# A change to a kernel

A Trainium2 kernel in raw Bass. Each change is traced through the code before it is run; then its result is given, and at the end why.

## The inputs

From the reference program:

~~~python
D_MODEL = 1024
BATCH = 1
SEQ = 512
DEPTH = 2
CHUNK = 128
SGU_GROUPS = 8
SGU_WIDTH = D_MODEL
SGU_GROUP_DIM = SGU_WIDTH // SGU_GROUPS
SB_HEADS = 8
SB_HEAD_DIM = 128
SB_WIDTH = SB_HEADS * SB_HEAD_DIM
Q_BLOCK = 128
D_FF = 4 * D_MODEL
CONV_WIDTH = 3
N_MOD = 6
EPS = 1e-6
IN_COLS = 2 * SGU_WIDTH + 3 * SB_WIDTH + 2 * D_MODEL
kernel_name = "hybrid_sgu_stickbreaking_convffn_trunk"
_drawn_inputs = setup_inputs
def setup_inputs(seed: int = 0) -> dict:
    key = jax.random.key(seed)
    ks = jax.random.split(key, 20)
    L, D = DEPTH, D_MODEL
    nrm = lambda k, shape, sc: jax.random.normal(k, shape, jnp.float32) * sc
    return {
        "x": nrm(ks[0], (BATCH, SEQ, D), 1.0),
        "c": nrm(ks[1], (BATCH, D), 1.0),
        "w_ada": nrm(ks[2], (L, D, N_MOD * D), 0.1 * D ** -0.5),
        "b_ada": nrm(ks[3], (L, N_MOD * D), 0.05),
        "g_pre_mix": 1.0 + nrm(ks[4], (L, D), 0.05),
        "g_post_mix": 1.0 + nrm(ks[5], (L, D), 0.05),
        "g_pre_ffn": 1.0 + nrm(ks[6], (L, D), 0.05),
        "g_post_ffn": 1.0 + nrm(ks[7], (L, D), 0.05),
        "w_in": nrm(ks[8], (L, D, IN_COLS), D ** -0.5),
        "g_sgu": 1.0 + nrm(ks[9], (L, SGU_WIDTH), 0.05),
        "w_spatial": nrm(ks[10], (L, SGU_GROUPS, CHUNK, CHUNK), CHUNK ** -0.5),
        "b_spatial": 1.0 + nrm(ks[11], (L, SGU_GROUPS, CHUNK), 0.1),
        "w_a_out": nrm(ks[12], (L, SGU_WIDTH, D), SGU_WIDTH ** -0.5),
        "w_b_out": nrm(ks[13], (L, SB_WIDTH, D), SB_WIDTH ** -0.5),
        "w_o": nrm(ks[14], (L, D, D), D ** -0.5),
        "w_up": nrm(ks[15], (L, D, 2 * D_FF), D ** -0.5),
        "conv_w": nrm(ks[16], (L, CONV_WIDTH, 2 * D_FF), CONV_WIDTH ** -0.5),
        "conv_b": nrm(ks[17], (L, 2 * D_FF), 0.02),
        "w_down": nrm(ks[18], (L, D_FF, D), D_FF ** -0.5),
    }
def setup_inputs(seed=0):
    import zlib
    import numpy as np
    out = dict(_drawn_inputs(seed))
    spreads = {}
    factors = {}
    for name, (base, spread) in spreads.items():
        noise = np.random.default_rng([zlib.crc32(name.encode()), seed]).standard_normal(out[name].shape)
        drawn = base * np.exp(spread * noise) if base else spread * noise
        out[name] = __import__('jax').numpy.asarray(drawn.astype(out[name].dtype))
    for name, factor in factors.items():
        out[name] = (out[name] * factor).astype(out[name].dtype)
    return out
~~~

## The kernel

This version passes the check below. Parts that the changes do not touch are left out, as marked.

~~~python
from contextlib import ExitStack
import concourse.bass as bass
from concourse import mybir
F32 = mybir.dt.float32
F32R = mybir.dt.float32r
BF16 = mybir.dt.bfloat16
ALU = mybir.AluOpType
ACT = mybir.ActivationFunctionType
P = 128
D = 1024
S = 512
DEPTH = 2
KT = D // P
NC = S // P
HEADS = 8
DFF = 4 * D
QUARTERS = 4
PAIRS = DFF // P
SCALE = float(P) ** -0.5
EPS = 1e-6
HALF = S // 2
U_V = 0
U_U = U_V + KT
U_HEAD = U_U + KT
U_GA = U_HEAD + 4 * HEADS
U_GB = U_GA + KT
U_O = U_GB + 2 * KT
U_FFN = U_O + KT
UPQ = PAIRS // QUARTERS
FQ = 2 * UPQ + KT
# ... lines 31 to 36 stand in the diff
        return k, slice(0, S)
    return 4 + k % 4, half(0 if k < 8 else 1)
C_BADA = 0
C_GPREM = 48
# ... lines 41 to 44 left out
C_CB = 88
# ... lines 46 to 49 left out
ADA_FIRST = 16
ADA_IN = MODS - ADA_FIRST
ADA_USES = ADA_IN + 1 + ADA_FIRST
def half(hf):
    return slice(hf * HALF, (hf + 1) * HALF)
def n_keys(j):
    return S - P * j
def build(nc, xT, cvec, w_stream, w_ada, cols_d, w_sp, b_sp, outT):
    with ExitStack() as ctx:
        def sb(name, shape, dt=F32):
            return ctx.enter_context(nc.sbuf_tensor(name, shape, dt))
        def sem(name):
            return ctx.enter_context(nc.semaphore(name))
        X = sb("X", [P, KT, S])
        HH, HL = sb("HH", [P, KT, S], F32R), sb("HL", [P, KT, S], F32R)
        AH, AL = sb("AH", [P, KT, S], F32R), sb("AL", [P, KT, S], F32R)
        OH, OL = sb("OH", [P, KT, S], F32R), sb("OL", [P, KT, S], F32R)
        M = sb("M", [P, KT, S])
        raw = sb("raw", [P, RAW, D])
        WH, WL = sb("WH", [P, RING, KT, P], F32R), sb("WL", [P, RING, KT, P], F32R)
        SC = sb("SC", [P, 14 * S], F32R)
        T = sb("T", [P, 5, S])
        ada = sb("ada", [P, D])
        cact = sb("cact", [P, D])
        cols = sb("cols", [P, DEPTH * COLS])
        mod = sb("mod", [P, DEPTH * MODS])
        acc = sb("acc", [P, ADA_FIRST])
        coef = sb("coef", [P, 3, KT])
# ... lines 78 to 84 stand in the diff
        mv = sb("mv", [P, NC, 2])
        rstd = sb("rstd", [P, NC])
        off = {j: sum(n_keys(i) for i in range(j)) for j in range(NC)}
        SPH = {j: SC[:, off[j]:off[j] + n_keys(j)] for j in range(NC)}
        SPL = {j: SC[:, 1280 + off[j]:1280 + off[j] + n_keys(j)] for j in range(NC)}
        ATH = {j: SPH[0] if j == 0 else SC[:, 2560 + off[j] - S:2560 + off[j] - S + n_keys(j)] for j in range(NC)}
# ... lines 91 to 95 left out
        Y_BANKS, X_BANKS = (6, 5), (7, 6)
        GA_BANKS = (0, 1, 2, 4)
        GB_BANKS = (5, 6, 7, 3)
        ps = [ctx.enter_context(nc.psum_tensor(f"ps{i}", [P, S], F32)) for i in range(8)]
        w_landed = [sem(f"w_landed{i}") for i in range(RAW)]
        w_hi, w_split, unit_done = sem("w_hi"), sem("w_split"), sem("unit_done")
        half_done = sem("half_done")
        x_landed, cols_landed, c_landed = sem("x_landed"), sem("cols_landed"), sem("c_landed")
        ada_landed, ada_used, ada_first = sem("ada_landed"), sem("ada_used"), sem("ada_first")
        ada0_landed = [sem(f"ada0_landed{i}") for i in range(3)]
        c_ready = sem("c_ready")
# ... lines 107 to 114 stand in the diff
        q_evac, k_evac, vb_evac, ao_evac = sem("q_evac"), sem("k_evac"), sem("vb_evac"), sem("ao_evac")
        q_split, k_split, vb_tr, vb_split = sem("q_split"), sem("k_split"), sem("vb_tr"), sem("vb_split")
        z_done, ln1p, sp_ready, sfx = sem("z_done"), sem("ln1p"), sem("sp_ready"), sem("sfx")
        arg_masked, attn32, attn_ready = sem("arg_masked"), sem("attn32"), sem("attn_ready")
# ... lines 119 to 127 stand in the diff
        def next_layer(l, size, k):
            return nc.s_assert_within(l * size + k + size, size, DEPTH * size - 1,
                                      skip_runtime_bounds_check_because="only where l + 1 is a layer")
        def col(l, c):
# ... lines 132 to 144 stand in the diff
                for s in range(RAW):
                    sp.wait_ge(w_split, i * RAW + (s + 1))
                    sp.dma_start(raw[:, s], w_stream[bass.ds(i * RAW + (s + RAW), 1)].rearrange("o p n -> (o p) n")
                                 ).then_inc(w_landed[s], 16)
            sp.wait_ge(x_new, (DEPTH * 2 + 1) * 2 * KT)
            sp.dma_start(outT, X[:, :, :]).then_inc(out_landed, 16)
            sp.wait_ge(out_landed, 16)
        @block.gpsimd
        def _(pool):
            nc.gpsimd.memset(ones[:, :], 1.0).then_inc(pool_consts, 1)
# ... lines 155 to 161 stand in the diff
                    pool.wait_ge(w_hi, i * RING + (s + 1))
                    nc.gpsimd.tensor_tensor(WL[:, s].rearrange("p k n -> p (k n)"), raw[:, s % RAW],
                                            WH[:, s].rearrange("p k n -> p (k n)").bitcast(F32),
                                            ALU.subtract).then_inc(w_split, 1)
        @block.scalar
        def _(act):
            def split(l, i, n):
                act.wait_ge(w_landed[n % RAW], (l * (UNITS // RAW) + i * (RING // RAW) + (n // RAW + 1)) * 16)
                act.wait_ge(unit_done, l * UNITS + i * RING + (n + 1))
                nc.scalar.activation(WH[:, n % RING].rearrange("p k n -> p (k n)"), raw[:, n % RAW],
                                     ACT.Copy).then_inc(w_hi, 1)
            def ahead(l, i, base, s):
                split(l, i, base + s + RING)
            def ready(l, i, base, s):
                act.wait_ge(unit_done, l * UNITS + i * 4 + (base + s + 1 + RING))
            def load_ada(l, j):
                act.wait_ge(ada_used, l * ADA_USES + j + 2)
                act.dma_start(ada[:, :], w_ada[bass.ds(l * MODS + (j + ADA_FIRST), 1)].rearrange("o p n -> (o p) n")
                              ).then_inc(ada_landed, 16)
            def square(n, hf, ms):
# ... lines 182 to 215 stand in the diff
                x_root(2 * l, 1)
                shifted(2 * l, 1)
                act.wait_ge(ada_used, l * ADA_USES + 1)
                act.dma_start(ada[:, :], b_sp[bass.ds(l, 1)].to_broadcast([P, D])).then_inc(bsp_landed, 16)
                act.dma_start(T[:, 3:5], w_sp[bass.ds(l, 1)].rearrange("o p n -> (o p) n").rearrange(
                    "p (a b) -> p a b", a=2)).then_inc(ws_landed, 16)
                with act.Fori(0, KT // 4) as i:
                    for s in range(4):
# ... lines 224 to 227 left out
                        nc.scalar.activation(T[:, s], ps[s][:, :], ACT.Gelu).then_inc(v_gelu, 1)
                        ahead(l, i, U_V, s)
                act.wait_ge(ln_var, l + 1)
                nc.scalar.activation(rstd[:, :], mv[:, :, 1], ACT.Sqrt, bias=eps[:, 0:1]).then_inc(ln_root, 1)
                with act.Fori(0, KT // 4) as i:
                    for s in range(4):
# ... lines 234 to 236 left out
                        nc.scalar.activation(T[:, s], ps[s][:, :], ACT.Gelu).then_inc(u_gelu, 1)
# ... lines 238 to 246 left out
                def head(h, first):
                    base = U_HEAD
                    ready(l, h, base, 0)
                    act.wait_ge(q_split, l * HEADS + h + 1)
                    nc.scalar.activation(T[:, 0], ps[0][:, :], ACT.Copy, scale=SCALE).then_inc(q_evac, 1)
# ... lines 252 to 257 left out
                    nc.scalar.activation(T[:, 1], ps[1][:, :], ACT.Copy).then_inc(k_evac, 1)
# ... lines 259 to 266 left out
                    for j in (3, 2, 1, 0):
# ... lines 268 to 278 left out
                        nc.scalar.activation(e, e, ACT.Ln, bias=1.0).then_inc(ln1p, 1)
# ... lines 280 to 303 left out
                act.sem_inc(act_stage, 1)
                with act.Fori(0, KT // 2) as i:
                    for s in range(4):
                        if s % 2 == 0:
                            ready(l, i, U_GB, s)
                            act.wait_ge(merged, l * KT + i * 2 + (s // 2 + 1))
                            nc.scalar.activation(T[:, s], ps[GB_BANKS[s]][:, :], ACT.Sigmoid).then_inc(gb_sig, 1)
                        ahead(l, i, U_GB, s)
                        load_ada(l, i * 4 + (2 * HEADS + s))
                nc.scalar.preload_act_table(ACT.Sqrt)
                act.wait_ge(merged, l * KT + (KT + 2))
# ... lines 315 to 338 stand in the diff
                def tap(l, q, i, s):
                    tile = q * UPQ + i * 2 + (s // 2 + PAIRS * (s % 2))
                    act.wait_ge(g_ready, (l * QUARTERS + q) * UPQ + i * 2 + (s // 2 + 1))
                    nc.scalar.activation(T[:, s], ps[s][:, :], ACT.Identity, scale=col(l, tile + (C_CW + 4 * PAIRS)),
                                         bias=col(l, tile + C_CB)).then_inc(tap2, 1)
                def quarter(q, last):
                    with act.Fori(0, UPQ // 2) as i:
                        for s in range(4):
# ... lines 347 to 356 left out
                            if s % 2:
                                act.wait_ge(conved, ((l * QUARTERS + q) * UPQ + i * 2) * 2 + (s + 4))
                                nc.scalar.activation(T[:, s - 1], T[:, s - 1], ACT.Gelu_apprx_tanh
                                                     ).then_inc(gelued, 1)
                    if not last:
                        for i in range(KT // 4):
                            for s in range(4):
                                ahead(l, q * (FQ // 4) + (2 * UPQ // 4 + i), U_FFN, s)
# ... lines 365 to 372 stand in the diff
                    quarter(q, False)
# ... lines 374 to 388 stand in the diff
                dve.wait_ge(unit_done, l * UNITS + i * 4 + (base + s + 1 + RING))
            def hi_lo(hi, lo, src, done):
                nc.vector.tensor_copy(hi, src)
                dve.drain()
                return nc.vector.tensor_tensor(lo, src, hi.bitcast(F32), ALU.subtract).then_inc(done, 1)
            def ada_unit(l, j):
                dve.wait_ge(ada_landed, l * MODS * 16 + (j + 1) * 16)
                nc.vector.tensor_tensor_reduce(out=ada[:, :], in0=ada[:, :], in1=cact[:, :], scale=1.0, scalar=0.0,
                                               op0=ALU.mult, op1=ALU.add, accum_out=acc[:, 0:1]).then_inc(ada_used, 1)
                dve.drain()
                nc.vector.tensor_tensor(mod[:, bass.ds(l * MODS + j + ADA_FIRST, 1)], acc[:, 0:1],
                                        col(l, j + (C_BADA + ADA_FIRST)), ALU.add)
                dve.drain()
            def modulation(sh, sc, g):
                nc.vector.tensor_copy(coef[:, 2], mod[:, bass.ds(sh, KT)])
# ... lines 404 to 414 stand in the diff
                    nc.vector.scalar_tensor_tensor(out=HL[:, m, t], in0=M[:, m, t],
# ... lines 416 to 423 stand in the diff
                    if m:
                        low(m - 1)
                low(KT - 1)
                dve.drain()
            def post_coef(l, which):
                gate, g = (GATE_F, C_GPOSTF) if which else (GATE_M, C_GPOSTM)
# ... lines 430 to 437 stand in the diff
                dve.drain()
                for m in ms:
# ... lines 440 to 455 stand in the diff
                                               accum_out=acc[:, k:k + 1]).then_inc(ada_first, 1)
            dve.drain()
# ... lines 458 to 463 stand in the diff
            dve.sem_inc(a_ready, 4)
            dve.sem_inc(q_split, 1)
            dve.sem_inc(k_split, 1)
            dve.sem_inc(o_split, 1)
# ... lines 468 to 488 stand in the diff
                with dve.Fori(0, KT // 4) as i:
                    for s in range(4):
                        dve.wait_ge(v_tr, l * KT + i * 4 + (s + 1 + 4))
                        nc.vector.tensor_copy(M_tok[:, :, bass.ds((i * 4 + s) * P, P)],
                                              ps[4 + s % 2][:, :].rearrange("p (c d) -> p c d", c=NC)
# ... lines 494 to 499 left out
                for c in range(NC):
                    ins = nc.vector.bn_aggr(mv[:, c], stats[:, c])
                ins.then_inc(ln_var, 1)
# ... lines 503 to 509 left out
                for c in range(NC):
                    src = M_tok[:, c].rearrange("p (g d) -> p g d", g=KT)
                    nc.vector.tensor_copy(AH[:, :, c * P:(c + 1) * P], src)
                dve.drain()
                for c in range(NC):
                    src = M_tok[:, c].rearrange("p (g d) -> p g d", g=KT)
# ... lines 516 to 519 left out
                dve.sem_inc(dve_stage, 1)
                with dve.Fori(0, KT // 4) as i:
                    for s in range(4):
# ... lines 523 to 526 left out
                        bias = ada[:, bass.ds(g * P, P)].unsqueeze(1).to_broadcast([P, NC, P])
# ... lines 528 to 579 left out
                dve.sem_inc(dve_stage, 1)
                with dve.Fori(0, KT // 4) as i:
                    for s in range(4):
                        m = M[:, bass.ds(i * 4 + s, 1)].rearrange("p o t -> p (o t)")
                        dve.wait_ge(ga_sig, l * KT + i * 4 + (s + 1))
                        nc.vector.tensor_tensor(m, m, T[:, s], ALU.mult).then_inc(ga_used, 1)
                dve.drain()
                with dve.Fori(0, KT // 2) as i:
                    for s in (1, 3):
# ... lines 589 to 593 left out
                        nc.vector.tensor_tensor(T[:, s - 1], T[:, s - 1],
                                                M[:, bass.ds(g, 1)].rearrange("p o t -> p (o t)"), ALU.add)
                        dve.drain()
                        hi_lo(AH[:, bass.ds(g, 1)].rearrange("p o t -> p (o t)"),
                              AL[:, bass.ds(g, 1)].rearrange("p o t -> p (o t)"), T[:, s - 1], merged)
                        ada_unit(l, i * 4 + (2 * HEADS + s - 1))
# ... lines 600 to 628 stand in the diff
                    with dve.Fori(0, UPQ // 2) as i:
                        for s in range(4):
                            tile = q * UPQ + i * 2 + (s // 2 + PAIRS * (s % 2))
                            dve.wait_ge(tap2, ((l * QUARTERS + q) * UPQ + i * 2) * 2 + (s + 1))
# ... lines 633 to 636 left out
                            nc.vector.scalar_tensor_tensor(out=T[:, s, 2:S], in0=ps[s][:, 0:S - 2],
                                                           scalar=col(l, tile + C_CW), in1=T[:, s, 2:S],
                                                           op0=ALU.mult, op1=ALU.add).then_inc(conved, 1)
                            if s % 2:
                                g = i * 2 + s // 2
                                dve.drain()
                                dve.wait_ge(gelued, (l * QUARTERS + q) * UPQ + g + 1)
# ... lines 644 to 647 left out
                            if s == 3:
                                with dve.If(l < DEPTH - 1):
                                    k = q * (UPQ // 2) + i
                                    dve.wait_ge(ada_landed, (l * MODS + k + (ADA_IN + 1)) * 16)
                                    nc.vector.tensor_tensor_reduce(
                                        out=ada[:, :], in0=ada[:, :], in1=cact[:, :], scale=1.0, scalar=0.0,
                                        op0=ALU.mult, op1=ALU.add, accum_out=acc[:, 0:1]).then_inc(ada_used, 1)
# ... lines 655 to 659 left out
                    if not last:
                        for m in range(KT):
                            n = q * (FQ // 4) + (2 * UPQ // 4 + m // 4)
                            ready(l, n, U_FFN, m % 4)
                            nc.vector.tensor_tensor(M[:, m], M[:, m], ps[4 + m % 2][:, :], ALU.add
                                                    ).then_inc(dn_added, 1)
                        dve.drain()
# ... lines 667 to 735 stand in the diff
                    pe.wait_ge(v_gelu, l * KT + i * 4 + (s + 1))
                    pe.wait_ge(v_copied, l * KT + i * 4 + (s + 1))
                    for c in range(NC):
# ... lines 739 to 755 stand in the diff
                def spatial(g):
                    if g >= 2:
                        pe.wait_ge(a_ready, l * KT + g - 1 + 4)
                    for c in range(NC):
                        last = mm3(ps[4 + g % 2][:, c * P:(c + 1) * P], AH[:, g, c * P:(c + 1) * P],
                                   AL[:, g, c * P:(c + 1) * P], WSH[:, g * P:(g + 1) * P],
                                   WSL[:, g * P:(g + 1) * P], True, True)
                    last.then_inc(f_done, 1)
# ... lines 764 to 773 left out
                def suffix(h, js):
                    for j in js:
                        pe.wait_ge(sp_ready, l * 32 + h * 4 + (NC - j))
                        for k in range(j, NC):
                            at = (k - j) * P
                            for part in (SPH[k], SPL[k]):
                                last = nc.tensor.matmul(ps[4 + j][:, at:n_keys(j)],
                                                        ntri[:, :] if k == j else nones[:, :], part, start=False,
                                                        stop=True, skip_group_check=True)
                        last.then_inc(sfx, 1)
                def values(h):
                    pe.wait_ge(o_split, l * HEADS + h + 1)
                    pe.wait_ge(vb_split, l * HEADS + h + 1 + 1)
                    for j in (3, 2, 1, 0):
                        pe.wait_ge(attn_ready, l * 32 + h * 4 + (NC - j))
                        out = ps[3][:, j * P:S]
                        vh, vl = VH[:, j * P:(j + 1) * P], VL[:, j * P:(j + 1) * P]
                        nc.tensor.matmul(out, vh, ATH[j], start=j == NC - 1, stop=False, skip_group_check=True)
                        nc.tensor.matmul(out, vh, ATL[j], start=False, stop=False, skip_group_check=True)
                        last = nc.tensor.matmul(out, vl, ATH[j], start=False, stop=j == 0, skip_group_check=True)
                    last.then_inc(av_done, 1)
# ... lines 795 to 800 left out
                def head(h, first):
# ... lines 802 to 823 left out
                    for c in range(NC):
                        last = nc.tensor.transpose(ps[2][:, c * P:(c + 1) * P], T[:, 2, c * P:(c + 1) * P],
                                                   ident[:, :])
                    last.then_inc(vb_tr, 1)
# ... lines 828 to 832 left out
                for u in range(KT):
# ... lines 834 to 842 left out
                    if u == 2:
                        values(HEADS - 1)
                pe.wait_ge(o_split, l * HEADS + HEADS + 1)
                pe.sem_inc(pe_stage, 1)
                with pe.Fori(0, KT // 2) as i:
# ... lines 848 to 895 stand in the diff
    from concourse.bass_utils import run_bass_kernel_spmd as run
    a = {k: np.asarray(v) for k, v in inputs.items()}
    L = DEPTH
    def units(w):
# ... lines 900 to 904 left out
    a_out, b_out, w_o, up = flat(a["w_a_out"]), flat(a["w_b_out"]), flat(a["w_o"]), flat(a["w_up"])
    pair = lambda *w: np.stack(w, axis=2).reshape(L, -1, P, KT * P)
    up = pair(up[:, :PAIRS], up[:, PAIRS:])
# ... lines 908 to 933 left out
~~~

## The check

Each version is built for the chip and then run in the instruction-level simulator with its race detector on. The run must end, and the outputs must be finite and agree with the reference within bounds. A version can fail by a data race, a semaphore race, a deadlock, NaN or inf, wrong values, a read of memory that it has not written, or a refusal by the build. The simulator fills memory that was never written with NaN and refuses most reads of bytes that still belong to an earlier tile. The race detector takes semaphore waits and drains, with what follows from them, as order. Queue order serves between TensorE's matmuls and transposes, except in the row-tile case below; on another engine it does not order a compute instruction's write after an earlier compute instruction's read, whatever the distance. It also counts as data races, when nothing orders them, two engines on one PSUM bank and 32-partition quadrant, reads included; two matmuls from different row tiles of one tiling mode into one bank and quadrant; and two Pool instructions in which different Q7 cores both read or both write the same 16 partitions, the cores being counted from each operand's start partition. A wait on an engine's compute instruction covers its earlier compute instructions. Most reads of SBUF or PSUM bytes last written under another tensor's name are refused, padding included.

## Change 1, to the kernel above

~~~diff
--- before.py
+++ after.py
@@ -31,6 +31,7 @@
 UNITS = U_FFN + QUARTERS * FQ
 RING = 4
 RAW = 2
+POSTED = {8: (0, 1, 2), 9: (3, 4, 5), 10: (6, 7)}
 DN_ITEMS = (QUARTERS - 1) * KT + 12
 def wo_item(k):
     if k < 4:
@@ -78,7 +79,8 @@
         eps = sb("eps", [P, 1])
         ident = sb("ident", [P, P])
         ones = sb("ones", [P, P])
-        tmp_tri = sb("tmp_tri", [P, P])
+        diag = sb("diag", [P, 2, P])
+        roots = sb("roots", [P, 2, 2])
         ntri, nones = sb("ntri", [P, P], F32R), sb("nones", [P, P], F32R)
         strict, negm = sb("strict", [P, P], BF16), sb("negm", [P, P], BF16)
         stats = sb("stats", [P, NC, 2, 6])
@@ -107,8 +109,10 @@
         bsp_landed, ws_landed = sem("bsp_landed"), sem("ws_landed")
         pool_consts, dve_consts = sem("pool_consts"), sem("dve_consts")
         ws_split = sem("ws_split")
-        xsq, xsum, xroot, xnorm, h_hi, h_ready = (sem(n) for n in ("xsq", "xsum", "xroot", "xnorm", "h_hi", "h_ready"))
-        y_sumsq, y_sum, y_root, x_new = (sem(n) for n in ("y_sumsq", "y_sum", "y_root", "x_new"))
+        xsq, xsum, xroot, x_inv, x_bc = (sem(n) for n in ("xsq", "xsum", "xroot", "x_inv", "x_bc"))
+        xnorm, h_hi, h_ready = sem("xnorm"), sem("h_hi"), sem("h_ready")
+        y_sq, y_acc, y_root, y_inv, y_bc = (sem(n) for n in ("y_sq", "y_acc", "y_root", "y_inv", "y_bc"))
+        x_new = sem("x_new")
         v_gelu, v_tr, v_copied = sem("v_gelu"), sem("v_tr"), sem("v_copied")
         ln_var, ln_root, vn_ready = sem("ln_var"), sem("ln_root"), sem("vn_ready")
         u_gelu, f_done, a_ready = sem("u_gelu"), sem("f_done"), sem("a_ready")
@@ -119,9 +123,9 @@
         av_done, o_split = sem("av_done"), sem("o_split")
         ga_sig, ga_used = sem("ga_sig"), sem("ga_used")
         gb_sig, merged = sem("gb_sig"), sem("merged")
-        wo_sq, wo_evac, wo_acc = sem("wo_sq"), sem("wo_evac"), sem("wo_acc")
+        wo_evac = sem("wo_evac")
         tap2, conved, gelued, g_ready = sem("tap2"), sem("conved"), sem("gelued"), sem("g_ready")
-        dn_added, dn_sq, dn_acc = sem("dn_added"), sem("dn_sq"), sem("dn_acc")
+        dn_added = sem("dn_added")
         out_landed = sem("out_landed")
         act_stage, dve_stage, pe_stage = sem("act_stage"), sem("dve_stage"), sem("pe_stage")
         block = ctx.enter_context(nc.Block())
@@ -132,13 +136,12 @@
             return cols[:, bass.ds(l * COLS + c, 1)]
         @block.sync
         def _(sp):
+            sp.dma_start(X[:, :, :], xT).then_inc(x_landed, 16)
             for k in range(ADA_FIRST):
                 if k >= 3:
                     sp.wait_ge(ada_first, k - 2)
                 sp.dma_start(ADA0[k % 3], w_ada[k]).then_inc(ada0_landed[k % 3], 16)
                 if k == 2:
-                    sp.dma_start(X[:, :, :], xT).then_inc(x_landed, 16)
-                if k == 8:
                     for n in range(RAW):
                         sp.dma_start(raw[:, n], w_stream[n]).then_inc(w_landed[n], 16)
             with sp.Fori(0, (DEPTH * UNITS - RAW) // RAW) as i:
@@ -155,7 +158,7 @@
             pool.wait_ge(pool_consts, 1)
             nc.gpsimd.affine_select(out=ident[:, :], in_=ones[:, :], pattern=[[-1, P]], compare_op=ALU.is_equal,
                                     fill=0.0, base=0, channel_multiplier=1)
-            nc.gpsimd.affine_select(out=tmp_tri[:, :], in_=ones[:, :], pattern=[[-1, P]], compare_op=ALU.is_ge,
+            nc.gpsimd.affine_select(out=diag[:, 0], in_=ones[:, :], pattern=[[-1, P]], compare_op=ALU.is_ge,
                                     fill=0.0, base=0, channel_multiplier=1).then_inc(pool_consts, 1)
             with pool.Fori(0, DEPTH * UNITS // RING) as i:
                 for s in range(RING):
@@ -182,34 +185,34 @@
                 for m in ms:
                     act.wait_ge(x_new, (n * 2 + hf) * KT + (m + 1))
                     nc.scalar.activation(M[:, m, half(hf)], X[:, m, half(hf)], ACT.Square).then_inc(xsq, 1)
-            def root(bank, hf, summed, rooted, count):
-                act.wait_ge(summed, count)
-                b = ps[bank][:, half(hf)]
-                nc.scalar.activation(b, b, ACT.Sqrt, bias=eps[:, 0:1], scale=1.0 / D).then_inc(rooted, 1)
+            def root(bank, hf, which, rooted):
+                nc.scalar.activation(roots[:, which], ps[bank][:, hf * HALF:hf * HALF + 2], ACT.Sqrt,
+                                     bias=eps[:, 0:1], scale=1.0 / D).then_inc(rooted, 1)
             def x_root(n, hf):
-                root(X_BANKS[hf], hf, xsum, xroot, n * 2 + (hf + 1))
+                act.wait_ge(xsum, n * 2 + (hf + 1))
+                root(X_BANKS[hf], hf, 0, xroot)
             def y_root_of(n, hf):
-                root(Y_BANKS[hf], hf, y_sum, y_root, n * 2 + (hf + 1))
-            def shifted(n, hf):
+                act.wait_ge(y_acc, n * 12 + (8 + 4 * hf + 2))
+                root(Y_BANKS[hf], hf, 1, y_root)
+            def shifted(n, hf, between=None):
                 for m in range(KT):
+                    if m == 4 and between:
+                        between()
                     act.wait_ge(xnorm, (n * 2 + hf) * KT + (m + 1))
                     nc.scalar.activation(HH[:, m, half(hf)], M[:, m, half(hf)], ACT.Identity,
                                          bias=coef[:, 2, m:m + 1]).then_inc(h_hi, 1)
-            def begin_layer(l):
-                for n in range(RING):
-                    split(l, 0, n)
-                square(2 * l, 0, range(KT))
-                x_root(2 * l, 0)
-                shifted(2 * l, 0)
             act.sem_inc(wo_evac, 2)
             act.dma_start(cact[:, :], cvec.to_broadcast([P, D])).then_inc(c_landed, 16)
             act.dma_start(cols[:, :], cols_d).then_inc(cols_landed, 16)
             act.wait_ge(c_landed, 16)
             nc.scalar.activation(cact[:, :], cact[:, :], ACT.Silu).then_inc(c_ready, 1)
+            act.wait_ge(x_landed, 16)
             act.wait_ge(dve_consts, 1)
-            act.sem_inc(act_stage, 1)
-            act.wait_ge(ada_first, ADA_FIRST)
-            begin_layer(0)
+            square(0, 0, range(KT))
+            x_root(0, 0)
+            for n in range(RING):
+                split(0, 0, n)
+            shifted(0, 0)
             act.sem_inc(act_stage, 1)
             with act.Fori(0, DEPTH) as l:
                 square(2 * l, 1, range(KT))
@@ -315,24 +318,21 @@
                 def wo_out(k):
                     u, cols_ = wo_item(k)
                     if 4 <= k < 8:
-                        act.wait_ge(half_done, l * 16 + (k + 1))
+                        act.wait_ge(half_done, l * 8 + (k - 4 + 1))
                     else:
                         ready(l, u // 4, U_O, u % 4)
-                    act.wait_ge(wo_acc, l * 12 + (k + 1))
-                    nc.scalar.activation(T[:, k % 2, cols_], ps[k % 2][:, cols_], ACT.Square).then_inc(wo_sq, 1)
+                    act.wait_ge(y_acc, l * 24 + (k + 1))
+                    nc.scalar.activation(T[:, k % 2, cols_], ps[k % 2][:, cols_], ACT.Square).then_inc(y_sq, 1)
                     nc.scalar.activation(M[:, u, cols_], ps[k % 2][:, cols_], ACT.Copy).then_inc(wo_evac, 1)
                     if not 4 <= k < 8:
                         ahead(l, u // 4, U_O, u % 4)
-                for k in range(8):
+                for k in range(12):
                     wo_out(k)
-                y_root_of(2 * l, 0)
-                for k, ms in ((8, (0,)), (9, (1, 2)), (10, (3, 4)), (11, ())):
-                    wo_out(k)
-                    square(2 * l + 1, 0, ms)
-                y_root_of(2 * l, 1)
-                square(2 * l + 1, 0, (5, 6, 7))
+                    if k == 7:
+                        y_root_of(2 * l, 0)
+                    square(2 * l + 1, 0, POSTED.get(k, ()))
                 x_root(2 * l + 1, 0)
-                shifted(2 * l + 1, 0)
+                shifted(2 * l + 1, 0, lambda: y_root_of(2 * l, 1))
                 square(2 * l + 1, 1, range(KT))
                 x_root(2 * l + 1, 1)
                 shifted(2 * l + 1, 1)
@@ -365,8 +365,8 @@
                 def dn_square(k):
                     u, cols_ = wo_item(k)
                     act.wait_ge(dn_added, l * DN_ITEMS + (DN_ITEMS - 12 + k + 1 + 2))
-                    act.wait_ge(dn_acc, l * 12 + (k + 1))
-                    nc.scalar.activation(T[:, k % 2, cols_], M[:, u, cols_], ACT.Square).then_inc(dn_sq, 1)
+                    act.wait_ge(y_acc, l * 24 + 12 + (k + 1))
+                    nc.scalar.activation(T[:, k % 2, cols_], M[:, u, cols_], ACT.Square).then_inc(y_sq, 1)
                 act.wait_ge(g_ready, l * PAIRS + 2)
                 act.sem_inc(act_stage, 1)
                 with act.Fori(0, QUARTERS - 1) as q:
@@ -374,15 +374,22 @@
                 act.wait_ge(g_ready, (l + 1) * PAIRS + 2 - UPQ)
                 quarter(QUARTERS - 1, True)
                 nc.scalar.preload_act_table(ACT.Sqrt)
-                for k in range(12):
+                for k in range(8):
                     dn_square(k)
                     if k < 4:
                         ahead(l, (QUARTERS - 1) * (FQ // 4) + 2 * UPQ // 4, U_FFN, k)
-                    if k == 8:
-                        y_root_of(2 * l + 1, 0)
-                y_root_of(2 * l + 1, 1)
+                y_root_of(2 * l + 1, 0)
                 with act.If(l < DEPTH - 1):
-                    begin_layer(l + 1)
+                    for k in range(8, 12):
+                        dn_square(k)
+                        square(2 * l + 2, 0, POSTED.get(k, ()))
+                        split(l + 1, 0, k - 8)
+                    x_root(2 * l + 2, 0)
+                    shifted(2 * l + 2, 0, lambda: y_root_of(2 * l + 1, 1))
+                with act.Else():
+                    for k in range(8, 12):
+                        dn_square(k)
+                    y_root_of(2 * l + 1, 1)
         @block.vector
         def _(dve):
             def ready(l, i, base, s):
@@ -404,11 +411,18 @@
                 nc.vector.scalar_tensor_tensor(out=coef[:, 0], in0=mod[:, bass.ds(sc, KT)], scalar=1.0,
                                                in1=cols[:, bass.ds(g, KT)], op0=ALU.add, op1=ALU.mult)
                 dve.drain()
-            def reciprocal(bank, hf, rooted, count):
+            def inverse(which, rooted, inverted, count):
                 dve.wait_ge(rooted, count)
-                nc.vector.reciprocal(ps[bank][:, half(hf)], ps[bank][:, half(hf)])
-                dve.drain()
-            def norm(n, hf):
+                nc.vector.reciprocal(roots[:, which], roots[:, which])
+                dve.drain()
+                for c in range(2):
+                    ins = nc.vector.tensor_scalar(diag[:, c], ident[:, :], roots[:, which, c:c + 1], None, ALU.mult)
+                ins.then_inc(inverted, 1)
+            def x_inverse(n, hf):
+                inverse(0, xroot, x_inv, n * 2 + (hf + 1))
+            def y_inverse(n, hf):
+                inverse(1, y_root, y_inv, n * 2 + (hf + 1))
+            def norm(n, hf, between={}):
                 t = half(hf)
                 def low(m):
                     dve.wait_ge(h_hi, (n * 2 + hf) * KT + (m + 1))
@@ -416,8 +430,10 @@
                                                    scalar=coef[:, 2, m:m + 1],
                                                    in1=HH[:, m, t].bitcast(F32), op0=ALU.add, op1=ALU.subtract
                                                    ).then_inc(h_ready, 1)
-                reciprocal(X_BANKS[hf], hf, xroot, n * 2 + (hf + 1))
+                dve.wait_ge(x_bc, n * 2 + (hf + 1))
                 for m in range(KT):
+                    if m in between:
+                        between[m]()
                     nc.vector.scalar_tensor_tensor(out=M[:, m, t], in0=X[:, m, t], scalar=coef[:, 0, m:m + 1],
                                                    in1=ps[X_BANKS[hf]][:, t], op0=ALU.mult, op1=ALU.mult
                                                    ).then_inc(xnorm, 1)
@@ -430,8 +446,9 @@
                 nc.vector.scalar_tensor_tensor(out=coef[:, 1], in0=mod[:, bass.ds(l * MODS + gate, KT)], scalar=1.0,
                                                in1=cols[:, bass.ds(l * COLS + g, KT)], op0=ALU.add, op1=ALU.mult)
                 dve.drain()
-            def post(hf, ms):
+            def post(n, hf, ms):
                 t = half(hf)
+                dve.wait_ge(y_bc, n * 2 + (hf + 1))
                 for m in ms:
                     nc.vector.scalar_tensor_tensor(out=M[:, m, t], in0=M[:, m, t], scalar=coef[:, 1, m:m + 1],
                                                    in1=ps[Y_BANKS[hf]][:, t], op0=ALU.mult, op1=ALU.mult)
@@ -440,16 +457,17 @@
                     nc.vector.tensor_tensor(X[:, m, t], X[:, m, t], M[:, m, t], ALU.add).then_inc(x_new, 1)
             dve.wait_ge(pool_consts, 2)
             nc.vector.memset(eps[:, :], EPS)
-            nc.vector.tensor_scalar(ntri[:, :], tmp_tri[:, :], -1.0, None, ALU.mult)
+            nc.vector.tensor_scalar(ntri[:, :], diag[:, 0], -1.0, None, ALU.mult)
             nc.vector.tensor_scalar(nones[:, :], ones[:, :], -1.0, None, ALU.mult)
-            nc.vector.tensor_scalar(strict[:, :], tmp_tri[:, :], -1.0, 1.0, ALU.mult, ALU.add)
-            nc.vector.tensor_scalar(negm[:, :], tmp_tri[:, :], -1e30, None, ALU.mult).then_inc(dve_consts, 1)
+            nc.vector.tensor_scalar(strict[:, :], diag[:, 0], -1.0, 1.0, ALU.mult, ALU.add)
+            nc.vector.tensor_scalar(negm[:, :], diag[:, 0], -1e30, None, ALU.mult).then_inc(dve_consts, 1)
             dve.drain()
+            dve.sem_inc(x_new, 2 * KT)
             dve.wait_ge(cols_landed, 16)
-            dve.wait_ge(x_landed, 16)
-            dve.sem_inc(x_new, 2 * KT)
             dve.wait_ge(c_ready, 1)
             for k in range(ADA_FIRST):
+                if k == 4:
+                    x_inverse(0, 0)
                 dve.wait_ge(ada0_landed[k % 3], 16 * (k // 3 + 1))
                 nc.vector.tensor_tensor_reduce(out=ADA0[k % 3], in0=ADA0[k % 3], in1=cact[:, :], scale=1.0,
                                                scalar=0.0, op0=ALU.mult, op1=ALU.add,
@@ -458,6 +476,7 @@
             nc.vector.tensor_tensor(mod[:, 0:ADA_FIRST], acc[:, :], cols[:, C_BADA:C_BADA + ADA_FIRST], ALU.add)
             dve.drain()
             modulation(SHIFT_M, SCALE_M, C_GPREM)
+            dve.wait_ge(x_landed, 16)
             norm(0, 0)
             dve.sem_inc(ada_used, 1)
             dve.sem_inc(v_copied, 2)
@@ -468,21 +487,20 @@
             dve.sem_inc(vb_split, 1)
             dve.sem_inc(ga_used, 4)
             dve.sem_inc(merged, 2)
-            dve.sem_inc(wo_acc, 2)
             dve.sem_inc(conved, 4)
             dve.sem_inc(g_ready, 2)
             dve.sem_inc(dn_added, 2)
-            dve.sem_inc(dn_acc, 2)
             with dve.Fori(0, DEPTH) as l:
                 with dve.If(l > 0):
                     for m in range(0, KT, 2):
-                        post(1, (m, m + 1))
+                        post(2 * l - 1, 1, (m, m + 1))
+                x_inverse(2 * l, 1)
                 norm(2 * l, 1)
                 dve.wait_ge(ws_landed, l * 16 + 16)
-                nc.vector.tensor_tensor(tmp_tri[:, :], strict[:, :], ident[:, :], ALU.add)
+                nc.vector.tensor_tensor(diag[:, 0], strict[:, :], ident[:, :], ALU.add)
                 dve.drain()
                 ws = T[:, 3:5].rearrange("p a b -> p (a b)").rearrange("p (g t) -> p g t", g=KT)
-                nc.vector.tensor_tensor(ws, ws, tmp_tri[:, :].unsqueeze(1).to_broadcast([P, KT, P]), ALU.mult)
+                nc.vector.tensor_tensor(ws, ws, diag[:, 0].unsqueeze(1).to_broadcast([P, KT, P]), ALU.mult)
                 dve.drain()
                 hi_lo(WSH, WSL, T[:, 3:5].rearrange("p a b -> p (a b)"), ws_split)
                 dve.drain()
@@ -600,29 +618,16 @@
                         ada_unit(l, i * 4 + (2 * HEADS + s))
                 modulation(l * MODS + SHIFT_F, l * MODS + SCALE_F, l * COLS + C_GPREF)
                 post_coef(l, 0)
-                nc.vector.memset(T[:, 2], 0.0)
-                dve.drain()
-                def add_squares(k, squared, added):
-                    _, cols_ = wo_item(k)
-                    dve.wait_ge(squared, l * 12 + (k + 1))
-                    nc.vector.tensor_tensor(T[:, 2, cols_], T[:, 2, cols_], T[:, k % 2, cols_], ALU.add
-                                            ).then_inc(added, 1)
-                    dve.drain()
-                for k in range(8):
-                    add_squares(k, wo_sq, wo_acc)
-                dve.drain().then_inc(y_sumsq, 1)
-                dve.wait_ge(wo_evac, l * 12 + 8 + 2)
-                reciprocal(Y_BANKS[0], 0, y_root, 4 * l + 1)
-                for k in range(8, 12):
-                    add_squares(k, wo_sq, wo_acc)
-                    if k == 11:
-                        dve.drain().then_inc(y_sumsq, 1)
-                    post(0, (2 * k - 16, 2 * k - 15))
-                dve.wait_ge(wo_evac, l * 12 + 12 + 2)
-                reciprocal(Y_BANKS[1], 1, y_root, 4 * l + 2)
-                norm(2 * l + 1, 0)
+                y_inverse(2 * l, 0)
+                dve.wait_ge(wo_evac, l * 12 + (8 + 2))
+                for ms in POSTED.values():
+                    post(2 * l, 0, ms)
+                x_inverse(2 * l + 1, 0)
+                norm(2 * l + 1, 0, {6: lambda: y_inverse(2 * l, 1)})
+                dve.wait_ge(wo_evac, l * 12 + (12 + 2))
                 for m in range(0, KT, 2):
-                    post(1, (m, m + 1))
+                    post(2 * l, 1, (m, m + 1))
+                x_inverse(2 * l + 1, 1)
                 norm(2 * l + 1, 1)
                 nc.vector.memset(M[:, :, :], 0.0)
                 def quarter(q, last):
@@ -667,69 +672,112 @@
                 def dn_add(k):
                     u, cols_ = wo_item(k)
                     if 4 <= k < 8:
-                        dve.wait_ge(half_done, l * 16 + (k + 9))
+                        dve.wait_ge(half_done, l * 8 + (k + 1))
                     else:
                         ready(l, (QUARTERS - 1) * (FQ // 4) + (2 * UPQ // 4 + u // 4), U_FFN, u % 4)
-                    nc.vector.tensor_tensor(M[:, u, cols_], M[:, u, cols_], ps[4 + k % 2][:, cols_], ALU.add
+                    nc.vector.tensor_tensor(M[:, u, cols_], M[:, u, cols_], ps[k % 2][:, cols_], ALU.add
                                             ).then_inc(dn_added, 1)
                 with dve.Fori(0, QUARTERS - 1) as q:
                     quarter(q, False)
                 quarter(QUARTERS - 1, True)
-                nc.vector.memset(T[:, 2], 0.0)
                 post_coef(l, 1)
                 for k in range(8):
                     dn_add(k)
-                    add_squares(k, dn_sq, dn_acc)
-                dve.drain().then_inc(y_sumsq, 1)
-                for k in range(8, 12):
+                y_inverse(2 * l + 1, 0)
+                for k in range(8, 11):
                     dn_add(k)
-                    if k == 8:
-                        add_squares(k, dn_sq, dn_acc)
-                        reciprocal(Y_BANKS[0], 0, y_root, 4 * l + 3)
-                    post(0, (2 * k - 16, 2 * k - 15))
-                    if k > 8:
-                        add_squares(k, dn_sq, dn_acc)
-                dve.drain().then_inc(y_sumsq, 1)
-                reciprocal(Y_BANKS[1], 1, y_root, 4 * l + 4)
+                    post(2 * l + 1, 0, POSTED[k])
                 with dve.If(l < DEPTH - 1):
                     modulation(next_layer(l, MODS, SHIFT_M), next_layer(l, MODS, SCALE_M),
                                next_layer(l, COLS, C_GPREM))
-                    norm(2 * l + 2, 0)
+                    x_inverse(2 * l + 2, 0)
+                    dn_add(11)
+                    norm(2 * l + 2, 0, {6: lambda: y_inverse(2 * l + 1, 1)})
                 with dve.Else():
+                    dn_add(11)
+                    y_inverse(2 * l + 1, 1)
                     for m in range(0, KT, 2):
-                        post(1, (m, m + 1))
+                        post(2 * l + 1, 1, (m, m + 1))
         @block.tensor
         def _(pe):
             def mm3(out, wh, wl, xh, xl, start, stop):
                 nc.tensor.matmul(out, wh, xh, start=start, stop=False)
                 nc.tensor.matmul(out, wh, xl, start=False, stop=False)
                 return nc.tensor.matmul(out, wl, xh, start=False, stop=stop)
-            def unit(l, i, base, s, bank, src, tiles=None, part=None):
+            def unit(l, i, base, s, bank, src, tiles=None, part=None, between={}):
                 t = slice(0, S) if part is None else half(part)
                 pe.wait_ge(w_split, l * UNITS + i * 4 + (base + s + 1))
                 for k in range(KT):
+                    if k in between:
+                        between[k]()
                     if tiles:
                         pe.wait_ge(tiles[0], tiles[1] + (k + 1))
                     last = mm3(ps[bank][:, t], WH[:, s, k], WL[:, s, k], src[0][:, k, t], src[1][:, k, t],
                                k == 0, k == KT - 1)
                 last.then_inc(half_done if part == 0 else unit_done, 1)
+            def together(l, base, units, n, hf, between={}):
+                t = half(hf)
+                for k in range(KT):
+                    if k in between:
+                        between[k]()
+                    pe.wait_ge(h_ready, (n * 2 + hf) * KT + (k + 1))
+                    for s in units:
+                        if k == 0 and hf == 0:
+                            pe.wait_ge(w_split, l * UNITS + (base + s + 1))
+                        last = mm3(ps[s][:, t], WH[:, s, k], WL[:, s, k], HH[:, k, t], HL[:, k, t],
+                                   k == 0, k == KT - 1)
+                        if k == KT - 1 and hf == 1:
+                            last.then_inc(unit_done, 1)
             H, A, O = (HH, HL), (AH, AL), (OH, OL)
+            def row_sum(bank, hf, sq, start, stop):
+                for c in range(2):
+                    last = nc.tensor.matmul(ps[bank][:, hf * HALF + c:hf * HALF + c + 1],
+                                            sq[:, hf * HALF + c * P:hf * HALF + (c + 1) * P], ones[:, 0:1],
+                                            start=start, stop=stop, skip_group_check=True)
+                return last
             def x_sum(n, hf, ms):
                 for m in ms:
                     pe.wait_ge(xsq, (n * 2 + hf) * KT + (m + 1))
-                    last = nc.tensor.matmul(ps[X_BANKS[hf]][:, half(hf)], ones[:, :], M[:, m, half(hf)],
-                                            start=m == 0, stop=m == KT - 1)
+                    last = row_sum(X_BANKS[hf], hf, M[:, m], m == 0, m == KT - 1)
                 if m == KT - 1:
                     last.then_inc(xsum, 1)
-            def y_sum_of(n, hf):
-                pe.wait_ge(y_sumsq, n * 2 + (hf + 1))
-                nc.tensor.matmul(ps[Y_BANKS[hf]][:, half(hf)], ones[:, :], T[:, 2, half(hf)], start=True, stop=True
-                                 ).then_inc(y_sum, 1)
+            def y_add(n, k):
+                pe.wait_ge(y_sq, n * 12 + (k + 1))
+                for hf in (0, 1) if k < 4 else (k // 8,):
+                    last = row_sum(Y_BANKS[hf], hf, T[:, k % 2], k == 0, k == 7 + 4 * hf)
+                last.then_inc(y_acc, 1)
+            def broadcast(bank, hf, inverted, done, count):
+                pe.wait_ge(inverted, count)
+                for c in range(2):
+                    last = nc.tensor.matmul(ps[bank][:, hf * HALF + c * P:hf * HALF + (c + 1) * P], ones[:, :],
+                                            diag[:, c], start=True, stop=True)
+                last.then_inc(done, 1)
+            def x_broadcast(n, hf):
+                broadcast(X_BANKS[hf], hf, x_inv, x_bc, n * 2 + (hf + 1))
+            def y_broadcast(n, hf):
+                broadcast(Y_BANKS[hf], hf, y_inv, y_bc, n * 2 + (hf + 1))
+            def last_outputs(n, output):
+                for k in range(12):
+                    between = {}
+                    if k:
+                        between[5] = lambda k=k: y_add(n, k - 1)
+                    if k == 11:
+                        between[3] = lambda: x_sum(n + 1, 0, POSTED[8])
+                    output(k, between)
+                    if k == 8:
+                        y_broadcast(n, 0)
+            def begin(l, base, n, before):
+                together(l, base, range(4), n, 0, before)
+                x_sum(n, 1, range(KT))
+                x_broadcast(n, 1)
+                together(l, base, (0, 1), n, 1)
             pe.sem_inc(unit_done, RING)
             pe.sem_inc(v_tr, 4)
             pe.sem_inc(vb_tr, 1)
+            pe.sem_inc(y_acc, 2)
             pe.wait_ge(dve_consts, 1)
             x_sum(0, 0, range(KT))
+            x_broadcast(0, 0)
             pe.sem_inc(pe_stage, 1)
             with pe.Fori(0, DEPTH) as l:
                 def v_transpose(i, s):
@@ -739,17 +787,20 @@
                         last = nc.tensor.transpose(ps[4 + s % 2][:, c * P:(c + 1) * P], T[:, s, c * P:(c + 1) * P],
                                                    ident[:, :])
                     last.then_inc(v_tr, 1)
-                def first_half(base, n):
-                    for s in range(4):
-                        unit(l, 0, base, s, s, H, None if s else (h_ready, n * 2 * KT), 0)
-                    x_sum(n, 1, range(KT))
-                first_half(U_V, 2 * l)
+                pe.wait_ge(dn_added, l * DN_ITEMS + 2)
+                def add_before():
+                    with pe.If(l > 0):
+                        y_add(2 * l - 1, 11)
+                def broadcast_before():
+                    with pe.If(l > 0):
+                        y_broadcast(2 * l - 1, 1)
+                begin(l, U_V, 2 * l, {2: add_before, 5: broadcast_before})
                 for i in range(KT // 4):
                     for s in range(4):
                         if i:
                             unit(l, i, U_V, s, s, H)
-                        else:
-                            unit(l, i, U_V, s, s, H, None if s else (h_ready, (4 * l + 1) * KT), 1)
+                        elif s > 1:
+                            unit(l, i, U_V, s, s, H, None, 1)
                         if s:
                             v_transpose(i, s - 1)
                     v_transpose(i, 3)
@@ -848,48 +899,48 @@
                     for s in range(4):
                         pe.wait_ge(merged, l * KT + i * 2 + (s // 2 + 1))
                         unit(l, i, U_GB, s, GB_BANKS[s], O if s % 2 else H)
-                for k in range(12):
+                def wo_out(k, between):
                     u, _ = wo_item(k)
                     pe.wait_ge(wo_evac, l * 12 + (k + 1))
                     unit(l, u // 4, U_O, u % 4, k % 2, A, None if k else (merged, l * KT + 2),
-                         None if k < 4 else k // 8)
-                    if k == 8:
-                        y_sum_of(2 * l, 0)
-                x_sum(2 * l + 1, 0, range(5))
-                y_sum_of(2 * l, 1)
-                x_sum(2 * l + 1, 0, (5, 6, 7))
-                def up(q, i, part=None):
-                    for s in range(4):
+                         None if k < 4 else k // 8, between)
+                last_outputs(2 * l, wo_out)
+                x_sum(2 * l + 1, 0, POSTED[9] + POSTED[10])
+                x_broadcast(2 * l + 1, 0)
+                def up(q, i, units=range(4), part=None):
+                    for s in units:
                         pe.wait_ge(conved, ((l * QUARTERS + q) * UPQ + i * 2) * 2 + (s + 1))
-                        unit(l, q * (FQ // 4) + i, U_FFN, s, s, H,
-                             None if s or part is None else (h_ready, ((2 * l + 1) * 2 + part) * KT), part)
-                def down(q, k, added, part=None):
+                        unit(l, q * (FQ // 4) + i, U_FFN, s, s, H, None, part)
+                def down(q, k, added, bank, part=None, between={}):
                     u = k if part is None else 4 + k % 4
                     pe.wait_ge(dn_added, l * DN_ITEMS + added + (k + 1))
-                    unit(l, q * (FQ // 4) + (2 * UPQ // 4 + u // 4), U_FFN, u % 4, 4 + k % 2, O,
-                         None if k else (g_ready, (l * QUARTERS + q) * UPQ + 2), part)
-                up(0, 0, 0)
-                x_sum(2 * l + 1, 1, range(KT))
-                up(0, 0, 1)
+                    unit(l, q * (FQ // 4) + (2 * UPQ // 4 + u // 4), U_FFN, u % 4, bank, O,
+                         None if k else (g_ready, (l * QUARTERS + q) * UPQ + 2), part, between)
+                pe.wait_ge(wo_evac, l * 12 + (12 + 2))
+                pe.wait_ge(conved, l * PAIRS * 2 + 4)
+                begin(l, U_FFN, 2 * l + 1, {2: lambda: y_add(2 * l, 11), 5: lambda: y_broadcast(2 * l, 1)})
+                up(0, 0, (2, 3), 1)
                 pe.sem_inc(pe_stage, 1)
                 with pe.Fori(1, UPQ // 2) as i:
                     up(0, i)
                 for k in range(KT):
-                    down(0, k, 0)
+                    down(0, k, 0, 4 + k % 2)
                 with pe.Fori(1, QUARTERS - 1) as q:
                     with pe.Fori(0, UPQ // 2) as i:
                         up(q, i)
                     for k in range(KT):
-                        down(q, k, q * KT)
+                        down(q, k, q * KT, 4 + k % 2)
                 with pe.Fori(0, UPQ // 2) as i:
                     up(QUARTERS - 1, i)
-                for k in range(12):
-                    down(QUARTERS - 1, k, (QUARTERS - 1) * KT, None if k < 4 else k // 8)
-                    if k == 8:
-                        y_sum_of(2 * l + 1, 0)
-                y_sum_of(2 * l + 1, 1)
+                pe.wait_ge(conved, (l + 1) * PAIRS * 2 + (4 - 2))
+                last_outputs(2 * l + 1, lambda k, between: down(QUARTERS - 1, k, (QUARTERS - 1) * KT, k % 2,
+                                                                None if k < 4 else k // 8, between))
                 with pe.If(l < DEPTH - 1):
-                    x_sum(2 * l + 2, 0, range(KT))
+                    x_sum(2 * l + 2, 0, POSTED[9] + POSTED[10])
+                    x_broadcast(2 * l + 2, 0)
+                with pe.Else():
+                    y_add(2 * l + 1, 11)
+                    y_broadcast(2 * l + 1, 1)
 def kernel(**inputs):
     import numpy as np
     import concourse.bacc as bacc
~~~

### Trace

1. Inventory in diff order.
- `POSTED` groups m as (0,1,2), (3,4,5), (6,7).
- `tmp_tri` becomes `diag` [P,2,P], and `roots` [P,2,2] is new.
- New semaphores are x_inv, x_bc, y_sq, y_acc, y_inv, y_bc. The wo_sq/wo_acc/dn_sq/dn_acc/y_sumsq/y_sum set goes.
- SP loads X first, and raw after k == 2.
- Pool's affine_select writes `diag[:, 0]`.
- ACT: `root` reads two PSUM columns into `roots`. The start-up order changes, `shifted` takes a hook, and wo_out, dn_square and the layer tail are rewritten.
- DVE: `inverse` builds diagonals, `post` waits y_bc, and add_squares goes. The last down items use banks 0/1.
- PE: adds `together`, `row_sum`, `y_add`, `broadcast`, `last_outputs` and `begin`.
- half_done now counts 8 per layer.

2. Shapes of the new matmuls. `row_sum` uses `sq[:, ...128 tokens]` as stationary and `ones[:, 0:1]` as moving, so the output is [128 tokens, 1] in column hf*256+c. `root` reads `ps[bank][:, hf*HALF:hf*HALF+2]`, both columns, and writes `roots[:, which]`, [P,2] in SBUF. `inverse` scales `ident` rows by `roots[:, which, c:c+1]`, and `broadcast` multiplies by `ones`, which puts 1/rms of token t in column t on every partition. The algebra and operand placement are legal.

3. Does diag get overwritten while PE reads it? Start-up: DVE writes it in `x_inverse(0, 0)`, and `norm(0,0)` waits x_bc. Before the next x_inverse or y_inverse there is either a `y_bc`/`x_bc` wait or an xroot that depends on an xsum issued after the broadcast on PE. In `norm(2l+1, 0, {6: y_inverse})`, x_bc is already waited. The mask write `diag[:, 0]` = strict + ident follows `norm(2l,1)`, which has waited x_bc. That is ordered.

4. Does `roots` have a write after read across engines? ACT writes roots[:,0] after xsum. PE issues those sums after waiting x_inv of the previous use, and x_inv sits on DVE's instruction that read roots. For index 1, y_acc of the next group plays the same role. Closed.

5. Counts for wo, l = 0. y_acc starts at 2. ACT item k waits y_acc k+1, which means y_add(k-2), issued inside output k-1. PE output k waits wo_evac k+1, with 2 pre-added. y_add(k-1) in output k waits y_sq k. After item 7 ACT waits y_acc 10, which is y_add(0..7), the last of them inside output 8. Then y_root, y_inv, and the y_broadcast after output 8. For l = 1 the base is 24, matching n*12 with n = 2. For down, 24l+12 matches n = 2l+1. The half_done waits are wo 1..4 and down 5..8, which agree with four per part-0 group.

6. Is there a cycle in the hooked norm? PE `together` at k = 2 calls y_add(11) with h_ready needed only up to 2. ACT `shifted` stops before m = 4 on y_acc 14, after giving h_hi 4. DVE gets low(0), low(1) out, so PE reaches k = 2 and y_add runs. ACT then goes on, and DVE reaches m = 6 with y_root present and low(4) done. PE at k = 5 waits y_inv, having needed only five tiles. DVE supplies it at m = 6. No cycle. The last-layer Else branches pair: y_add(11), y_root, y_inverse, y_broadcast, post.

7. Bank conflicts. y half 0 is in bank 6, y half 1 in bank 5, x half 0 in bank 7, x half 1 in bank 6. While DVE posts from bank 6, PE's y_add(8..11) writes bank 5 and x_sum POSTED[8] writes bank 7. x_sum(n,1) writes bank 6 only after xsq of half 1, whose x_new comes from post half 1, later than the half-0 reads. ACT's root reads are followed by a PE write only through x_inv/y_inv. Banks 0/1 for begin are protected by `wo_evac ... 12 + 2` or `dn_added l*DN_ITEMS + 2`. For the last down, `conved (l+1)*64 + 2` covers the readers of banks 0 and 1.

8. Start-up reads. ACT waits x_landed before `square(0,0)`. DVE waits x_landed before norm. M and WH are now written before ada_first reaches 16. Whether ADA0 shares bytes with them stands in left-out lines 91-95, so nothing rests on it.

9. Written bits in `row_sum`. Is the loop over c with `start=start` sound? Trace x_sum(0,0) on bank 7:
- m = 0, c = 0, start True: clears the bank's bits, writes column 0, sets bit 0.
- m = 0, c = 1, start True: the Trainium skill's PSUM page says a first_mm clears has_written over the whole 2 KiB bank on the written quadrants, not only its own columns. Bit 0 is cleared again, column 1 is written and bit 1 set.
- m = 1, c = 0, start False: bit 0 is clear, so it overwrites. The sum from m = 0 is lost and bit 0 is set.
- m = 1, c = 1: bit 1 is set, so it adds.
- m = 2..7 add to both.

Column 0 ends with the squares of m = 1..7 only, and column 1 with all eight. `skip_group_check=True` turns off the group check on this. No instruction restores the lost term.

10. Size of the loss. For tokens 0..127 and 256..383, the mean square comes to about 7/8 of its value, and 1/rms to about sqrt(8/7), some 7% too large. `y_add` repeats it: k = 0 starts c = 0 then c = 1 in bank 6, and likewise in bank 5, so tile 0 is dropped from the first chunk of each half. Every x and y norm of both layers is touched. The last post norm adds a branch term about 7% too large straight to X and the output. The values stay finite: root reads only written columns.

11. Compare `values`, which gives start only on the first matmul (j = 3) into bank 3, with later columns finding clear bits. That fits the rule; `row_sum` does not.

12. Weighing. Orders, counts and banks traced close. The lost first term is certain on every schedule and exceeds what a kernel with hi/lo split products would be allowed. The remaining doubt is the unseen ADA0 placement, which could bring an earlier race. The forecast is finite wrong values.

Verdict before the run: it gives wrong values (chance of passing: 4 in 100).

### Result

The version deadlocked.

~~~text
DeadlockException: Deadlock detected!
simulate(): machine quiescent with 15 timeline(s) still parked — deadlock:
  Core 0: ACT waits for DVE, DVE waits for ACT.
  The program has branches, so an instruction said to be still to come may never run.
  Core 0: ACT is stuck at I-1812 (RegisterAlu, just before kernel.py:369): dn_added (Sem170) is 37 and must be >= 38. DVE I-3298 (TensorTensor, kernel.py:669) adds 1 on each pass of its loop, and DVE is stuck in that loop at I-3610; 20 more instructions would add to it.
  Core 0: DVE is stuck at I-3610 (Reciprocal, kernel.py:416): xroot (Sem123) is 4 and must be >= 5. ACT I-249 (Activation, kernel.py:189) adds 1 on each pass of its loop, and ACT is stuck in that loop at I-1812; 3 more instructions would add to it.
  Core 0: SP is stuck at I-7625 (FusedRegOps, just before kernel.py:150): w_split (Sem103) is 179 and must be >= 180. PL I-130 (TensorTensor, kernel.py:166) adds 1 on each pass of its loop, and PL is stuck in that loop at I-142; 3 more instructions would add to it.
  Core 0: PL is stuck at I-142 (TensorTensor, kernel.py:166): w_hi (Sem102) is 179 and must be >= 180. ACT I-315 (Activation, k
~~~

## Trying a fix

ACT at kernel.py:369 is in `dn_square(11)` of layer 0: 36 - 12 + 11 + 1 + 2 = 38 against `dn_added` 37, so only `dn_add(11)` is missing. DVE at 416 is in `x_inverse(2 * l + 2, 0)`, wanting `xroot` 2 * 2 + 1 = 5. The change places that call before `dn_add(11)`, while ACT's `x_root(2 * l + 2, 0)` follows `dn_square(11)`: a cycle. SP and PL trail behind ACT; PL's text is cut. The repair must run `dn_add(11)` first, as the `Else` branch does; moving DVE's line leaves ACT's order whole. `x_inverse(2l+1, 0)` waits behind no such item. Step 9's fault also remains: in `row_sum`, chunk 1's start clears chunk 0's bits, dropping one tile, so only `c == 0` may start.

~~~diff
--- before.py
+++ after.py
@@ -691,6 +691,6 @@
                     modulation(next_layer(l, MODS, SHIFT_M), next_layer(l, MODS, SCALE_M),
                                next_layer(l, COLS, C_GPREM))
+                    dn_add(11)
                     x_inverse(2 * l + 2, 0)
-                    dn_add(11)
                     norm(2 * l + 2, 0, {6: lambda: y_inverse(2 * l + 1, 1)})
                 with dve.Else():
@@ -734,5 +734,5 @@
                     last = nc.tensor.matmul(ps[bank][:, hf * HALF + c:hf * HALF + c + 1],
                                             sq[:, hf * HALF + c * P:hf * HALF + (c + 1) * P], ones[:, 0:1],
-                                            start=start, stop=stop, skip_group_check=True)
+                                            start=start and c == 0, stop=stop, skip_group_check=True)
                 return last
             def x_sum(n, hf, ms):
~~~

PE's item 11 needs `dn_add(9)`, the first posted squares and `y_sq` of item 10, all available before `x_inverse`, so `dn_add(11)` can run and free ACT. Counts stay the same. With one start per bank, chunk 1 finds its bit clear, overwrites, then both columns accumulate; no other start enters an open sum's bank. The main risk is a hidden race, above all from the earlier writes to `M` and `WH` beside the unseen `ADA0`. A pass is likelier than not. Chance of passing: 80 in 100.

The patched version deadlocked.

~~~text
DeadlockException: Deadlock detected!
simulate(): machine quiescent with 15 timeline(s) still parked — deadlock:
  Core 0: DVE waits for PE, PE waits for ACT, ACT waits for DVE.
  The program has branches, so an instruction said to be still to come may never run.
  Core 0: DVE is stuck at I-3671 (TensorTensor, kernel.py:678): unit_done (Sem104) is 355 and must be >= 356. PE I-4016 (Matmult, kernel.py:706) adds 1 on each pass of its loop, and PE is stuck in that loop at I-7531; 83 more instructions would add to it.
  Core 0: PE is stuck at I-7531 (Matmult, kernel.py:734): xsq (Sem121) is 64 and must be >= 65. ACT I-217 (Activation, kernel.py:187) adds 1 on each pass of its loop, and ACT is stuck in that loop at I-1870; 31 more instructions would add to it.
[cut]
~~~

### A second try, on top of the first

The first cycle is gone; another fault behind it shows. PE at kernel.py:734 wants `xsq` 65 and has 64. In `x_sum`, (n * 2 + 0) * 8 + 1 = 65 gives n = 4, the norm after layer 1. `between[3]` in `last_outputs(2 * l + 1, ...)` requests it in every layer, inside output 11. ACT squares for `2 * l + 2` only under `act.If(l < DEPTH - 1)`; its `Else` has none, so 64 is final. PE never ends output 11, DVE's `dn_add(11)` stays at `unit_done` 355 of 356, and ACT, whose line is cut, likely waits in `dn_square(11)`. A repair must give this hook the same condition on PE. Only the down call needs it: the `w_o` call always has its norm, and the later sums already stand under `pe.If`.

~~~diff
--- before.py
+++ after.py
@@ -757,5 +757,5 @@
             def y_broadcast(n, hf):
                 broadcast(Y_BANKS[hf], hf, y_inv, y_bc, n * 2 + (hf + 1))
-            def last_outputs(n, output):
+            def last_outputs(n, output, posted_sum):
                 for k in range(12):
                     between = {}
@@ -763,5 +763,5 @@
                         between[5] = lambda k=k: y_add(n, k - 1)
                     if k == 11:
-                        between[3] = lambda: x_sum(n + 1, 0, POSTED[8])
+                        between[3] = posted_sum
                     output(k, between)
                     if k == 8:
@@ -905,5 +905,5 @@
                     unit(l, u // 4, U_O, u % 4, k % 2, A, None if k else (merged, l * KT + 2),
                          None if k < 4 else k // 8, between)
-                last_outputs(2 * l, wo_out)
+                last_outputs(2 * l, wo_out, lambda: x_sum(2 * l + 1, 0, POSTED[8]))
                 x_sum(2 * l + 1, 0, POSTED[9] + POSTED[10])
                 x_broadcast(2 * l + 1, 0)
@@ -934,6 +934,9 @@
                     up(QUARTERS - 1, i)
                 pe.wait_ge(conved, (l + 1) * PAIRS * 2 + (4 - 2))
+                def next_sum():
+                    with pe.If(l < DEPTH - 1):
+                        x_sum(2 * l + 2, 0, POSTED[8])
                 last_outputs(2 * l + 1, lambda k, between: down(QUARTERS - 1, k, (QUARTERS - 1) * KT, k % 2,
-                                                                None if k < 4 else k // 8, between))
+                                                                None if k < 4 else k // 8, between), next_sum)
                 with pe.If(l < DEPTH - 1):
                     x_sum(2 * l + 2, 0, POSTED[9] + POSTED[10])
~~~

Layer 0 keeps its schedule. In layer 1 output 11 now runs without the missing squares, frees `dn_add(11)` and `dn_square(11)`, and the three `Else` branches pair up to `x_new` 16 + 64 = 80, which SP awaits. The branch stands inside an accumulation, as `add_before` already does in `together`. What remains is a late race or a wrong value near the end; the whole of layer 0 and nearly all of layer 1 have run, which makes that less likely. Chance of passing: 88 in 100.

The patched version passed the check.

The run confirms all the edits together, on the simulator and not on a chip; the start flag had no run of its own. The patch cures both cycles and keeps the overlap. "all available before `x_inverse`" fails in layer 1, whose posted squares never come. Both "must"s are too strong: ACT could take `x_root` before `dn_square(11)`, and the hooked tiles could be summed after output 11.

## Why change 1 failed

The code decides this: on an engine that runs in order, a wait holds back everything behind it. DVE's wait for the next norm's root stood ahead of the last down item, which ACT needs before it takes that root. Before the change, all of `dn_add` preceded `norm(2 * l + 2, 0)`, which then held the `xroot` wait.

The second cycle follows the same rule across a branch: a wait that runs in every layer, with a count that grows with the layer, needs that count to be reached in every layer. Before the change, PE's `x_sum(2 * l + 2, 0, range(KT))` stood wholly under `pe.If(l < DEPTH - 1)`, matching ACT's `begin_layer(l + 1)`.

The lost first term comes from the PSUM page's zero region. Formerly, in `x_sum`, one matmul per tile covered the whole half, and `y_sum_of` was a single matmul, so each sum had one start.

A chip would be harmed too: the waits are in the program, and the Trainium skill's page on debugging hangs names unsatisfiable waits as a cause.

The trace in hindsight. Step 6 examined only the hooked `norm` and wrote "No cycle"; no step walked DVE's `x_inverse(2 * l + 2, 0)` then `dn_add(11)` against ACT's `dn_square(11)` then `x_root`. Step 5's counts stopped short of item 11 of the down product.

Step 6 also says "The last-layer Else branches pair". In the failing version they do not: `last_outputs` hooks `x_sum(n + 1, 0, POSTED[8])` unconditionally, and ACT's `Else` has no square for it. The first deadlock hid this, and the second run showed it. In the patched version the down product's hook stands under `pe.If(l < DEPTH - 1)`.

Step 9's lost first term is a real fault by the PSUM page, though no run reached a comparison of values with it in place. The patched version has `start=start and c == 0`. Step 12 ranked it first although a deadlock precedes any comparison of values. Its "Orders, counts and banks traced close" is also false: neither the order of `x_inverse(2 * l + 2, 0)` and `dn_add(11)` nor the last layer's `xsq` count closes.

To carry over. When a change moves a wait earlier, write both engines' orders side by side around its new place, and check that nothing the other engine needs first is issued behind that wait. For a hook shared by all layers, count its wait in the last layer as well.
